# A fourth Strassen-type group in the first up block of the later MLP quarters, with new homes for its operand buffers and a smaller DMA scratch

A Trainium2 kernel in raw Bass, reviewed for correctness before it was run.

## The reference

~~~python
import math
import jax, jax.numpy as jnp
from jax import lax
import numpy as np
D_MODEL = 2048
BATCH = 1
SEQ = 256
DEPTH = 1
EPS = 1e-6
BLOCK_Q = 128
CONV_WIDTH = D_MODEL // 2
CONV_GROUPS = 8
CONV_TAPS = 3
FOX_HEAD_DIM = 128
FOX_HEADS = (D_MODEL // 2) // FOX_HEAD_DIM
FOX_WIDTH = FOX_HEADS * FOX_HEAD_DIM
MEM_TOKENS = 256
MEM_HEADS = 4
MEM_HEAD_DIM = (D_MODEL // 2) // MEM_HEADS
MEM_WIDTH = MEM_HEADS * MEM_HEAD_DIM
N_BRANCHES = 3
D_FF = 4 * D_MODEL
IN_COLS = 3 * CONV_WIDTH + 3 * FOX_WIDTH + FOX_HEADS + MEM_WIDTH + N_BRANCHES * D_MODEL
kernel_name = "hybrid_gated_conv_fox_memxattn_block"
def _rms(x, g):
    xf = x.astype(jnp.float32)
    y = xf * lax.rsqrt(jnp.mean(xf * xf, axis=-1, keepdims=True) + EPS)
    return (y * g.astype(jnp.float32)).astype(x.dtype)
def _causal_dwconv(u, w):
    s = u.shape[1]
    up = jnp.pad(u, ((0, 0), (CONV_TAPS - 1, 0), (0, 0)))
    y = w[0] * up[:, 0:s]
    for i in range(1, CONV_TAPS):
        y = y + w[i] * up[:, i:i + s]
    return y
def _forgetting_attention(q, k, v, log_f):
    b, s, h, d = q.shape
    nb = s // BLOCK_Q
    c = jnp.cumsum(log_f, axis=1).transpose(0, 2, 1)
    qh = q.transpose(0, 2, 1, 3)
    kh = k.transpose(0, 2, 1, 3)
    vh = v.transpose(0, 2, 1, 3)
    q_blocks = qh.reshape(b, h, nb, BLOCK_Q, d).transpose(2, 0, 1, 3, 4)
    c_blocks = c.reshape(b, h, nb, BLOCK_Q).transpose(2, 0, 1, 3)
    pos_blocks = jnp.arange(s).reshape(nb, BLOCK_Q)
    kpos = jnp.arange(s)
    scale = 1.0 / math.sqrt(d)
    def one_block(args):
        qb, cb, pb = args
        logits = jnp.einsum('bhqd,bhkd->bhqk', qb, kh,
                            preferred_element_type=jnp.float32) * scale
        logits = logits + (cb[..., None] - c[:, :, None, :])
        logits = jnp.where(pb[:, None] >= kpos[None, :], logits, -jnp.inf)
        p = jax.nn.softmax(logits, axis=-1)
        return jnp.einsum('bhqk,bhkd->bhqd', p.astype(vh.dtype), vh)
    out = lax.map(one_block, (q_blocks, c_blocks, pos_blocks))
    return out.transpose(1, 0, 3, 2, 4).reshape(b, s, h * d)
def _memory_attention(qm, mem, mem_norm_g, w_mem_kv, mem_q_g, mem_k_g):
    b, s, _, _ = qm.shape
    m = mem.shape[1]
    kv = _rms(mem, mem_norm_g) @ w_mem_kv
    km = kv[..., :MEM_WIDTH].reshape(b, m, MEM_HEADS, MEM_HEAD_DIM)
    vm = kv[..., MEM_WIDTH:].reshape(b, m, MEM_HEADS, MEM_HEAD_DIM)
    qm = _rms(qm, mem_q_g)
    km = _rms(km, mem_k_g)
    logits = jnp.einsum('bshd,bmhd->bhsm', qm, km,
                        preferred_element_type=jnp.float32) / math.sqrt(MEM_HEAD_DIM)
    p = jax.nn.softmax(logits, axis=-1)
    out = jnp.einsum('bhsm,bmhd->bshd', p.astype(vm.dtype), vm)
    return out.reshape(b, s, MEM_WIDTH)
def setup_inputs(seed: int = 0) -> dict:
    key = jax.random.key(seed)
    ks = jax.random.split(key, 20)
    f32 = jnp.float32
    def nrm(k, shape, fan_in):
        return jax.random.normal(k, shape, f32) * (fan_in ** -0.5)
    def gain(k, n):
        return 1.0 + 0.02 * jax.random.normal(k, (n,), f32)
    return {
        "x": jax.random.normal(ks[0], (BATCH, SEQ, D_MODEL), f32),
        "mem": jax.random.normal(ks[1], (BATCH, MEM_TOKENS, D_MODEL), f32),
        "norm1_g": gain(ks[2], D_MODEL),
        "w_in": nrm(ks[3], (D_MODEL, IN_COLS), D_MODEL),
        "b_f": jax.random.uniform(ks[4], (FOX_HEADS,), f32, minval=1.0, maxval=4.0),
        "conv_w": nrm(ks[5], (CONV_TAPS, CONV_WIDTH), CONV_TAPS),
        "fox_q_g": gain(ks[6], FOX_HEAD_DIM),
        "fox_k_g": gain(ks[7], FOX_HEAD_DIM),
        "mem_norm_g": gain(ks[8], D_MODEL),
        "w_mem_kv": nrm(ks[9], (D_MODEL, 2 * MEM_WIDTH), D_MODEL),
        "mem_q_g": gain(ks[10], MEM_HEAD_DIM),
        "mem_k_g": gain(ks[11], MEM_HEAD_DIM),
        "w_conv_out": nrm(ks[12], (CONV_WIDTH, D_MODEL), CONV_WIDTH),
        "w_fox_out": nrm(ks[13], (FOX_WIDTH, D_MODEL), FOX_WIDTH),
        "w_mem_out": nrm(ks[14], (MEM_WIDTH, D_MODEL), MEM_WIDTH),
        "w_out": nrm(ks[15], (D_MODEL, D_MODEL), D_MODEL),
        "norm2_g": gain(ks[16], D_MODEL),
        "w_up": nrm(ks[17], (D_MODEL, D_FF), D_MODEL),
        "w_down": nrm(ks[18], (D_FF, D_MODEL), D_FF),
    }
def reference(x, mem, norm1_g, w_in, b_f, conv_w, fox_q_g, fox_k_g, mem_norm_g,
              w_mem_kv, mem_q_g, mem_k_g, w_conv_out, w_fox_out, w_mem_out,
              w_out, norm2_g, w_up, w_down):
    b, s, _ = x.shape
    for _layer in range(DEPTH):
        h = _rms(x, norm1_g)
        proj = h @ w_in
        o = 0
        conv_bg = proj[..., o:o + CONV_WIDTH]; o += CONV_WIDTH
        conv_cg = proj[..., o:o + CONV_WIDTH]; o += CONV_WIDTH
        conv_v = proj[..., o:o + CONV_WIDTH]; o += CONV_WIDTH
        fq = proj[..., o:o + FOX_WIDTH]; o += FOX_WIDTH
        fk = proj[..., o:o + FOX_WIDTH]; o += FOX_WIDTH
        fv = proj[..., o:o + FOX_WIDTH]; o += FOX_WIDTH
        f_logit = proj[..., o:o + FOX_HEADS]; o += FOX_HEADS
        mq = proj[..., o:o + MEM_WIDTH]; o += MEM_WIDTH
        gate_logit = proj[..., o:o + N_BRANCHES * D_MODEL]
        y_conv = conv_bg * _causal_dwconv(conv_cg * conv_v, conv_w)
        o_conv = y_conv @ w_conv_out
        fq = _rms(fq.reshape(b, s, FOX_HEADS, FOX_HEAD_DIM), fox_q_g)
        fk = _rms(fk.reshape(b, s, FOX_HEADS, FOX_HEAD_DIM), fox_k_g)
        fv = fv.reshape(b, s, FOX_HEADS, FOX_HEAD_DIM)
        log_f = jax.nn.log_sigmoid(f_logit.astype(jnp.float32) + b_f.astype(jnp.float32))
        o_fox = _forgetting_attention(fq, fk, fv, log_f) @ w_fox_out
        mq = mq.reshape(b, s, MEM_HEADS, MEM_HEAD_DIM)
        o_mem = _memory_attention(mq, mem, mem_norm_g, w_mem_kv, mem_q_g, mem_k_g) @ w_mem_out
        g = jax.nn.sigmoid(gate_logit).reshape(b, s, N_BRANCHES, D_MODEL)
        merged = g[:, :, 0] * o_conv + g[:, :, 1] * o_fox + g[:, :, 2] * o_mem
        x = x + merged @ w_out
        h2 = _rms(x, norm2_g)
        x = x + jnp.square(jax.nn.relu(h2 @ w_up)) @ w_down
    return x
_drawn_inputs = setup_inputs
def setup_inputs(seed=0):
    import zlib
    import numpy as np
    out = dict(_drawn_inputs(seed))
    spreads = {}
    factors = {'norm1_g': 2.925,
     'fox_q_g': 27.696,
     'fox_k_g': 32.698,
     'mem_norm_g': 8.0,
     'mem_q_g': 8.0,
     'mem_k_g': 8.0,
     'norm2_g': 13.016}
    for name, (base, spread) in spreads.items():
        noise = np.random.default_rng([zlib.crc32(name.encode()), seed]).standard_normal(out[name].shape)
        drawn = base * np.exp(spread * noise) if base else spread * noise
        out[name] = __import__('jax').numpy.asarray(drawn.astype(out[name].dtype))
    for name, factor in factors.items():
        out[name] = (out[name] * factor).astype(out[name].dtype)
    return out
~~~

## The kernel before

This version passed the check below.

Parts that the change does not touch are left out, as marked.

~~~python
from contextlib import ExitStack
import concourse.bass as bass
from concourse import mybir
F32 = mybir.dt.float32
F32R = mybir.dt.float32r
BF16 = mybir.dt.bfloat16
ALU = mybir.AluOpType
ACT = mybir.ActivationFunctionType
AX_X = mybir.AxisListType.X
P = 128
D = 2048
TOK = 2
KT = D // P
CW = D // 2
EPS = 1e-6
NEG = -1e30
FH, MH = 8, 4
D_FF = 4 * D
COLS = 512
PK = 2
WARM = 60
HALVES = 3
PPB = KT // PK
HALF = PPB // 2
RING = 4
C_CONV_B, C_CONV_C, C_CONV_V = 0, CW, 2 * CW
C_FQ, C_FK, C_FV = 3 * CW, 4 * CW, 5 * CW
C_F = 6 * CW
C_MQ = C_F + FH
C_GATE = C_MQ + CW
NBC = CW // COLS
NBD = D // COLS
B_KV = 0
B_MQ = B_KV + NBD
B_FQ = B_MQ + NBC
B_FK = B_FQ + NBC
B_FV = B_FK + NBC
B_CC = B_FV + NBC
B_CV = B_CC + NBC
B_CB = B_CV + NBC
B_GATE = B_CB + NBC
B_PROJ = B_GATE + 3 * NBD
B_WO = B_PROJ + 3 * NBD
B_FF = B_WO + NBD
QUARTERS = D_FF // D
B_END = B_FF + 2 * NBD * QUARTERS
# ... lines 47 to 63 left out
G_MK = 0
G_MQ = G_MK + MH
G_FQ = G_MQ + MH
G_FK = G_FQ + FH // 2
G_CONV = G_FK + FH // 2
G_MERGED = G_CONV + CW // P
G_X2 = G_MERGED + 2 * NBD
G_FF = G_X2 + 2 * NBD
def tr_bank(g):
    return (6, 4, 5, 7)[g] if g < G_MQ else g if g < G_FQ else 7 if g < G_CONV else 4 + g % 4 if g < G_X2 else 6 + g % 2
HEAD_SLOTS = [64 + 8 * h for h in range(MH)] + [96 + 3 * h for h in range(FH + 2)]
MK_SLOT, MQ_SLOT, FQ_SLOT, FK_SLOT = 28, 60, 76, 92
X_AT = 16
F_SLOT = first(B_MQ)
CONV_SLOT = first(B_GATE) + 2
STRAIGHT = 2
CONV_STEP = 2
def merged_end(j):
    return end(B_PROJ + 3 * j + 2)
def taken_at(b):
    return 18 + b if b < 2 else end(b) + 3
ORDER_4_7, ORDER_3_5_7, ORDER_1_4_7 = (0, 1, 2, 4, 3, 5, 6, 7), (0, 1, 2, 3, 4, 5, 6, 7), (0, 3, 1, 2, 5, 4, 6, 7)
DOWN_3_5_7, DOWN_2_4_6 = (0, 2, 3, 1, 4, 5, 6, 7), (0, 2, 1, 3, 5, 4, 7, 6)
FIRST_QUARTER = ((ORDER_3_5_7, (3, 5, 7)), (ORDER_3_5_7, (3, 5, 7)), (DOWN_3_5_7, (3, 5, 7)), (DOWN_2_4_6, (2, 4, 6)))
LATER_QUARTER = ((ORDER_1_4_7, (1, 4, 7)),) + FIRST_QUARTER[1:]
UP_K, DOWN_K = (3, 5, 7), (1, 5, 7)
def k_order(q, blk):
    return (LATER_QUARTER if q else FIRST_QUARTER)[blk][0]
def fast_at(q, blk):
    return (LATER_QUARTER if q else FIRST_QUARTER)[blk][1]
GROUPS = KT // PK
WIDE = 2 * COLS
FF_BLOCKS = 2 * D // WIDE
UPS = D // WIDE
FF_PIECES = FF_BLOCKS * 2 * GROUPS
C22, C12, C21, C11, P5, P6, P7, P1 = range(8)
S_1, S_2, S_3, S_4 = range(4)
T_1, T_3, T_2, T_4 = range(4)
GATE_FAST = (2, 4, 6)
SCRATCH = 4096
LATE_BANKS = (1, 2)
GATE_BLOCKS = 1 + (B_PROJ - B_GATE - STRAIGHT) // 2
def gate_piece(jb, at=0):
    return first(B_GATE + STRAIGHT if jb else B_CB) + 2 * (GROUPS * max(0, jb - 1) + at)
def in_cb(n):
    return first(B_CB) <= n < first(B_GATE)
def gate_index(jb, at):
    return len(GATE_FAST) * jb + GATE_FAST.index(at)
def gate_before(jb, at):
    return max(gate_piece(b, a) for b in range(jb + 1) for a in GATE_FAST if (b, a) < (jb, at))
def ff_piece(q, blk=0, at=0):
    return first(B_FF) + FF_PIECES * q + 2 * (GROUPS * blk + at)
def added(number):
    return sum(divmod(m, FF_BLOCKS)[1] >= UPS for m in range(number))
def ff_place(n):
# ... lines 119 to 141 left out
R_FQ = R_CW + 3 * (CW // P)
R_FK = R_FQ + 1
R_MQ = R_FK + 1
R_MK = R_MQ + 2
R_WF = R_MK + 2
WF_WIDE = 2 * FH
R_BF = R_WF + KT * FH
R_ALL = R_BF + FH
def out_chunk(k):
    return FH + 2 * k if k < MH else k - MH
MEM_T_PARTS = (1, 1, 1, 1, 2, 2, 4, 4)
MEM_SPANS = ((0, 256), (256, 512))
FOX_SPANS = ((0, P), (P, 3 * P))
# ... lines 155 to 163 left out
def build(nc, t, out):
    ctx = ExitStack()
    with ctx:
        def sb(name, shape, dt):
            return ctx.enter_context(nc.sbuf_tensor(name, shape, dt))
        def two_views(name_a, shape_a, dt_a, name_b, shape_b, dt_b):
            with ExitStack() as once:
                a = once.enter_context(nc.sbuf_tensor(name_a, shape_a, dt_a))
            return a, sb(name_b, shape_b, dt_b)
        def sem(name):
            return ctx.enter_context(nc.semaphore(name))
        raw_all = sb("raw", [P, RING, PK * COLS], F32)
        whi_all = sb("whi", [P, RING, PK * COLS], F32R)
        wlo_all = sb("wlo", [P, RING, PK * COLS], F32R)
        raw, whi, wlo = [[w[:, i, :].rearrange("p (k n) -> p k n", k=PK) for i in range(RING)]
                         for w in (raw_all, whi_all, wlo_all)]
        lhs_a = sb("lhs_a", [P, 2, KT, TOK * P], F32R)
        lhs_b = sb("lhs_b", [P, 2, KT, TOK * P], F32R)
        with ExitStack() as mlp_only:
            comb = mlp_only.enter_context(nc.sbuf_tensor("comb", [P, 5, COLS], F32))
            s_raw = mlp_only.enter_context(nc.sbuf_tensor("s_raw", [P, 4, P], F32))
            a_raw = mlp_only.enter_context(nc.sbuf_tensor("a_raw", [P, 4, P], F32))
        y_parts, conv = two_views("y_parts", [P, 2, CW // P, TOK * P], F32R,
                                  "conv", [P, 2, CW // P, TOK * P], F32)
        with ExitStack() as mlp_only:
            def mlp(name, shape, dt):
                return mlp_only.enter_context(nc.sbuf_tensor(name, shape, dt))
            t_raw = mlp("t_raw", [P, 4, COLS], F32)
            t_hi = mlp("t_hi", [P, 4, COLS], F32R)
            t_lo = mlp("t_lo", [P, 4, COLS], F32R)
            s_up_two = mlp("s_up", [P, 2, len(UP_K) - 1, 4, P], F32R)
            s_down_two = mlp("s_down", [P, 2, len(DOWN_K) - 1, 4, P], F32R)
            raw_f_a = mlp("raw_f_a", [P, 2 * PK, COLS], F32)
        with ExitStack() as memory_only:
            parts_r = memory_only.enter_context(nc.sbuf_tensor("wide_parts", [P, 3 * D * TOK], F32R))
        pool_f = sb("wide", [P, 3 * D * TOK], F32)
        act_parts = lhs_a
        with ExitStack() as gates_only:
            def for_gates(name, shape, dt):
                return gates_only.enter_context(nc.sbuf_tensor(name, shape, dt))
            gs_two = for_gates("gs_parts", [P, 2, len(GATE_FAST) - 1, 4, P], F32R)
            gt_hi = for_gates("gt_hi", [P, 4, COLS], F32R)
        with ExitStack() as gates_only:
            gates_only.enter_context(nc.sbuf_tensor("gs_parts_again", [P, 2, len(GATE_FAST) - 1, 4, P], F32R))
            ga_raw = gates_only.enter_context(nc.sbuf_tensor("ga_raw", [P, 4, P], F32))
            gs_raw = gates_only.enter_context(nc.sbuf_tensor("gs_raw", [P, 4, P], F32))
            p_parts = gates_only.enter_context(nc.sbuf_tensor("p_parts", [P, 2, 512], F32R))
# ... lines 211 to 214 left out
        with ExitStack() as gates_only:
            gt_raw_a = gates_only.enter_context(nc.sbuf_tensor("gt_raw_a", [P, 2, COLS], F32))
        with ExitStack() as gates_only:
            gt_lo_a = gates_only.enter_context(nc.sbuf_tensor("gt_lo_a", [P, 2, COLS], F32R))
        wf_parts, stage = two_views("wf_parts", [P, WF_WIDE * KT + P], F32R,
                                    "stage", [P, TOK, COLS], F32)
        with ExitStack() as gates_only:
            gt_raw_b = gates_only.enter_context(nc.sbuf_tensor("gt_raw_b", [P, 2, COLS], F32))
        with ExitStack() as gates_only:
            gt_lo_b = gates_only.enter_context(nc.sbuf_tensor("gt_lo_b", [P, 2, COLS], F32R))
        sel, junk = two_views("sel", [P, FH, P], F32R, "junk", [P, TOK * COLS], F32)
        with ExitStack() as mlp_only:
            s_up_third = mlp_only.enter_context(nc.sbuf_tensor("s_up_third", [P, 2, 4, P], F32R))
        prob = sb("prob", [P, 520], F32)
        prob_t = sb("prob_t", [P, 512], F32)
        ident = sb("ident", [P, P], F32)
        ident_h = sb("ident_h", [P, P], BF16)
        decay = sb("decay", [P, TOK * P], F32R)
        mask = sb("mask", [P, P], BF16)
        col = sb("col", [P, R_ALL], F32)
        sm = sb("sm", [P, 240], F32)
        room = iter(range(sm.shape[1]))
        def small(n):
            at = [next(room) for _ in range(n)][0]
            return sm[:, at:at + n]
        q_sb = pool_f[:, 0:2048]
        k_sb = pool_f[:, 2048:4096]
        v_sb = pool_f[:, 4096:6144].rearrange("p (t n) -> p t n", t=TOK)
        mq_sb = pool_f[:, 6144:8192]
        mk_sb = pool_f[:, 8192:10240]
        mv_sb = pool_f[:, 10240:12288].rearrange("p (t n) -> p t n", t=TOK)
        lo_at = [y_parts[:, i, :, :].rearrange("p c m -> p (c m)") for i in range(2)]
        mq_parts = [parts_r[:, 6144:8192], lo_at[0]]
        mk_parts = [parts_r[:, 8192:10240], lo_at[1]]
        mv_parts = [v.rearrange("p (t n) -> p t n", t=TOK)
                    for v in (lhs_b[:, 0, 0:FH, :].rearrange("p c m -> p (c m)"), parts_r[:, 10240:12288])]
        raw_t = pool_f[:, 0:4096].rearrange("p (k m) -> p k m", k=KT)
        mem_sb = pool_f[:, 4096:8192].rearrange("p (t n) -> p t n", t=TOK)
        gates = pool_f[:, :].rearrange("p (t n) -> p t n", t=TOK)
        gt_raw = [gt_raw_a[:], gt_raw_b[:]]
        s_up = [s_up_two[:, :, 0], s_up_third[:], s_up_two[:, :, 1]]
        s_downs = [s_down_two[:, :, 0], s_down_third[:], s_down_two[:, :, 1]]
        wf_raw, b_f = col[:, R_WF:R_BF], col[:, R_BF:R_ALL]
        u_pad, tap_sum, y_sb = prob[:, 0:2 + TOK * P], prob_t[:, 0:256], prob_t[:, 256:512]
        upto = stage[:, 1, 0:TOK * P]
        nlf_cols = stage[:, 1, TOK * P:2 * TOK * P].rearrange("p (t n) -> p t n", t=TOK)
        f_rows, f_sum = prob[:, 0:TOK * P], prob[:, TOK * P:TOK * P + FH]
        warm = prob[:, 0:P // 2]
        conv_u = conv[:, 0, :, :].rearrange("p c m -> p (c m)")
        conv_b = conv[:, 1, :, :].rearrange("p c m -> p (c m)")
        r_mem, r_x, r_2 = small(2), small(2), small(2)
        ss_mem, ss_x, ss_2 = small(2), small(2), small(8)
        ss_k8, ss_q8 = small(16), small(16)
# ... lines 268 to 275 left out
        bank_all = ctx.enter_context(nc.psum_tensor("bank", [P, 8, 512], F32))
# ... lines 277 to 367 left out
        def _(sp):
            def load(n, src):
                if n >= RING:
                    sp.wait_ge(lo_ready, n - RING + 1)
                sp.dma_start(raw[n % RING], src).then_inc(landed[n % RING], 16)
            def load_block(b):
                for k in range(0, KT if not B_PROJ <= b < B_WO else CW // P, PK):
                    load(first(b) + k // PK, source(b)[:, k:k + PK, :])
            def load_mem_t(c):
                s = slice(sum(MEM_T_PARTS[:c]), sum(MEM_T_PARTS[:c + 1]))
                sp.dma_start(raw_t[:, s, :], mem_t_dram[:, s, :]).then_inc(mem_t_landed[c], 16)
            def load_half(n, side):
                landing = landed[n] if side else half_landed[n]
                sp.dma_start(raw[n][:, side, :], w_kv[:, n, COLS * side:COLS * (side + 1)]).then_inc(landing, 16)
            load_half(0, 0)
            load_mem_t(0)
            sp.dma_start(col[:], t["cols"]).then_inc(col_landed, 16)
            load_half(0, 1)
            for n in range(1, first(B_MQ)):
# ... lines 387 to 395 left out
                if n < KT:
                    if n >= RING:
                        sp.wait_ge(lo_ready, n - RING + 1)
                    sp.dma_start(raw_all[:, n % RING:n % RING + 1, :],
                                 w_kv[:, n:n + 1, 0:WIDE]).then_inc(landed[n % RING], 16)
# ... lines 401 to 403 left out
                if n in (7, 9):
                    tok = (n - 7) // 2
                    sp.dma_start(mem_sb[:, tok, :], mem_dram[:, tok, :]).then_inc(mem_landed[tok], 16)
                if n in (12, 15, 18, 21):
                    c = (n - 12) // 3
                    s = slice(4 * c, 4 * (c + 1))
                    sp.dma_start(raw_t[:, s, :], x_t_dram[:, s, :]).then_inc(x_t_landed[c], 16)
                if n in (17, 19):
                    tok = (n - 17) // 2
                    sp.wait_ge(squares, tok + 1)
                    sp.dma_start(mem_sb[:, tok, :], x_dram[:, tok, :]).then_inc(x_landed[tok], 16)
            def load_wide(jb):
                for at in range(GROUPS):
# ... lines 417 to 426 left out
            for b in range(B_PROJ, B_FF):
                load_block(b)
                if b == B_PROJ + 1:
                    sp.wait_ge(piece_used, first(B_PROJ))
                    for tok in range(TOK):
                        sp.dma_start(x_sb[:, tok, :], x_dram[:, tok, :]).then_inc(x_again[tok], 16)
            def load_ff(n, src):
                if is_fast(n):
                    if freed_by(n) < 0:
                        sp.wait_ge(merged_ready, NBD)
                    else:
                        sp.wait_ge(lo_ready, freed_by(n) + 1)
                    f = fast_index(*ff_place(n)[:3])
                    sp.dma_start(raw_f[f % 2].rearrange("p (k s) n -> p k (s n)", k=PK), src
                                 ).then_inc(fast_landed[f % 2], 16)
                    return
                sp.wait_ge(lo_ready, freed_by(n) + 1)
                slot = plain(n) % RING
                sp.dma_start(raw[slot], src).then_inc(landed[slot], 16)
            for quarter in range(QUARTERS):
                for n in load_order(quarter):
                    q, blk, at, side = ff_place(n)
                    pair = k_order(q, blk)[at]
                    k = slice(PK * pair, PK * (pair + 1))
                    c = WIDE * (blk % UPS) + COLS * side
                    if is_fast(n) and side:
                        continue
                    width = WIDE if is_fast(n) else COLS
                    if blk < UPS:
                        load_ff(n, w_up[:, k, D * q + c:D * q + c + width])
                    else:
                        load_ff(n, w_down[q, :, k, c:c + width])
            for c in range(NBD - 1):
                sp.wait_ge(x_added, 32 * added(FF_BLOCKS * QUARTERS - 1))
                sp.wait_ge(ff_done, 2 * FF_BLOCKS * (QUARTERS - 1) + 2 * UPS + c + 1)
                sp.dma_start(out_dram[:, :, COLS * c:COLS * (c + 1)],
                             x_sb[:, :, COLS * c:COLS * (c + 1)]).then_inc(stored, 16)
            for tok in range(TOK):
                sp.wait_ge(tail_ready, tok + 1)
                sp.dma_start(out_dram[:, tok, D - COLS:D],
                             x_sb[:, tok, D - COLS:D]).then_inc(stored, 16)
            sp.wait_ge(stored, 16 * (NBD - 1 + TOK))
        @block.gpsimd
        def _(pool):
            pool.memset(ident[:], 0.0).then_inc(zeroed, 1)
            pool.memset(ident_h[:], 0.0).then_inc(zeroed, 1)
            pool.memset(upto, 1.0).then_inc(zeroed, 1)
            pool.memset(mask[:], 0.0).then_inc(zeroed, 1)
            pool.wait_ge(zeroed, 4)
            for m in (ident, ident_h):
                pool.affine_select(out=m[:], in_=m[:], compare_op=ALU.not_equal, fill=1.0, base=0,
                                   pattern=[[-1, P]], channel_multiplier=1).then_inc(consts, 1)
            pool.affine_select(out=upto[:, 0:P], in_=upto[:, 0:P], compare_op=ALU.is_ge, fill=0.0,
                               base=0, pattern=[[1, P]], channel_multiplier=-1).then_inc(consts, 1)
            pool.affine_select(out=mask[:], in_=mask[:], compare_op=ALU.is_ge, fill=NEG, base=0,
                               pattern=[[-1, P]], channel_multiplier=1).then_inc(consts, 1)
            pool.wait_ge(normed, 4)
            row = [ident[:, at:at + FH].unsqueeze(2).to_broadcast([P, FH, P]) for at in (0, 32)]
            pool.tensor_tensor(sel[:], row[0], row[1], ALU.add).then_inc(sel_ready, 1)
            for number in range(FF_BLOCKS * QUARTERS - 1):
                blk = number % FF_BLOCKS
                if blk < UPS:
                    continue
                for side in range(2):
                    c = WIDE * (blk - UPS) + COLS * side
                    pool.wait_ge(ff_done, 2 * number + side + 1)
                    pool.dma_start(x_sb[:, :, c:c + COLS], halves[side],
                                   accum_op=ALU.add).then_inc(x_added, 16)
        @block.scalar
        def _(act):
            def split(n):
                slot = plain(n) % RING
                act.wait_ge(landed[slot], 16 * (plain(n) // RING + 1))
                if n >= RING:
                    act.wait_ge(piece_used, n - RING + 1)
                act.activation(whi[n % RING], raw[slot], ACT.Copy).then_inc(hi_ready, 1)
            def empty(b, outs, scale, func=ACT.Copy):
                act.wait_ge(piece_used, max(end(b) + 1, KT))
                for tok in range(TOK):
                    src = bank[banks_of(b)[tok]]
                    if len(outs[tok].shape) == 3:
                        src = src.rearrange("p (c n) -> p c n", n=P)
                    last = act.activation(outs[tok], src, func, scale=scale[:, tok:tok + 1])
# ... lines 510 to 719 left out
            def a_copy(bk, gain=None):
# ... lines 721 to 725 left out
                last.then_inc(a_copied, 1)
            def s_hi(i, dst):
                act.wait_ge(s_made, 4 * (i + 1))
                act.activation(dst[:, 0], s_raw[:], ACT.Copy).then_inc(s_hi_ready, 1)
# ... lines 730 to 742 left out
            def wo_events(n):
                for j in range(NBD):
# ... lines 745 to 753 left out
                    for a in range(2):
                        if n == e + 6 + a:
                            g, pair = G_X2 + 2 * j + a, 2 * j + a
                            if pair in UP_K:
                                act.wait_ge(tr_made, g + 1)
                                if UP_K.index(pair):
                                    act.wait_ge(s_made, 4 * UP_K.index(pair))
                                a_copy(tr_bank(g), R_N2 + PK * pair)
                            operand_hi(g, lhs_b, PK * pair, R_N2)
# ... lines 763 to 777 left out
            def quarter(q):
                def upper(blk, at, sides=(0, 1)):
                    for side in sides:
                        split(ff_piece(q, blk, at) + side)
# ... lines 782 to 787 left out
                def fast(blk, at):
                    n = ff_piece(q, blk, at)
                    fast_upper(n, fast_index(q, blk, at))
                    if q == 0:
                        for side in range(2):
                            wo_events(n + side)
                def t_hi_of(blk, at):
                    before = [n for n in range(ff_piece(0), ff_piece(q, blk, at)) if is_fast(n)]
                    t_upper(fast_index(q, blk, at), before[-1] if before else None)
# ... lines 797 to 801 left out
                    if number:
                        act.wait_ge(ff_done, 2 * number)
                    act.activation(comb[:, 3, :], bank[P1], ACT.Copy).then_inc(p1_copied, 1)
                def c_copy(blk, side):
                    pq, pblk, number = block_of_sums(blk)
                    if GROUPS - 1 in fast_at(pq, pblk):
                        act.wait_ge(c_made, 2 * last_fast(pq, pblk) + 1 + side)
                    else:
                        act.wait_ge(piece_used, ff_piece(q, blk) - 1 + side)
                    if number:
                        act.wait_ge(ff_done, 2 * number)
                    if added(number):
                        act.wait_ge(x_added, 32 * added(number))
                    act.wait_ge(tr_made, G_FF + GROUPS * pq + 4 * min(pblk, UPS))
                    act.activation(halves[side], bank_all[:, 2 * side:2 * side + 2, :], ACT.Copy).then_inc(c_out, 1)
                def relu_square(blk, side):
                    at = FF_BLOCKS * q + blk - 1
                    z, count = halves[side], 2 * (UPS * q + blk - 1) + side + 1
                    if q == 0 and blk == 1 and side == 0:
                        act.wait_ge(norm2_ready, 1)
                    act.wait_ge(ff_done, 2 * at + side + 1)
                    for tok in range(TOK):
                        act.activation(z[:, tok, :], z[:, tok, :], ACT.Relu,
                                       scale=r_2[:, tok:tok + 1]).then_inc(relu_ready, 1)
                    act.wait_ge(relu_ready, TOK * count)
                    act.activation(z, z, ACT.Square).then_inc(sq_ready, 1)
                def act_hi(blk, side):
                    for a in range(2):
                        pair = 4 * (blk - 1) + 2 * side + a
                        g = G_FF + GROUPS * q + pair
                        if pair in DOWN_K:
                            act.wait_ge(tr_made, g + 1)
                            act.wait_ge(s_made, 4 * (len(UP_K) + len(DOWN_K) * q + DOWN_K.index(pair)))
                            a_copy(4 + 2 * side + a)
                        plain_hi(g, PK * pair, act_parts, bk=4 + 2 * side + a)
                upper(0, 0)
                if q:
                    t_hi_of(0, 1)
                    c_copy(0, 0)
                    c_copy(0, 1)
                    fast(0, 1)
                    upper(0, 2)
                    upper(0, 3)
                    fast(0, 4)
                    t_hi_of(0, 4)
                    upper(0, 5)
                    upper(0, 6)
                    fast(0, 7)
                    t_hi_of(0, 7)
                else:
                    upper(0, 1)
                    t_hi_of(0, 3)
                    upper(0, 2)
                    fast(0, 3)
                    upper(0, 4)
                    fast(0, 5)
                    t_hi_of(0, 5)
                    upper(0, 6)
                    s_hi(2, s_up[2])
                    fast(0, 7)
                    t_hi_of(0, 7)
                down_sums = len(UP_K) + len(DOWN_K) * q
                upper(1, 0)
                c_copy(1, 0)
                c_copy(1, 1)
                p1_copy((q, 0, FF_BLOCKS * q))
                upper(1, 1)
                t_hi_of(1, 3)
                upper(1, 2)
                relu_square(1, 0)
                relu_square(1, 1)
# ... lines 873 to 920 left out
        def _(dve):
# ... lines 922 to 970 left out
            def head_squares(b, region, c, dst):
# ... lines 972 to 974 left out
                step(dve.tensor_reduce(dst, junk[:].rearrange("p (c n) -> p c n", n=P), AX_X, ALU.add))
            def scale_heads(region, r, halves):
                v = region.rearrange("p (h a t n) -> p a t h n", a=halves, t=TOK, n=P)
                r = r.rearrange("p (h t) -> p t h", t=TOK)
# ... lines 979 to 1023 left out
            def gate_sums(jb, at):
# ... lines 1025 to 1033 left out
                dve.wait_ge(gt_made, 3 * f + 1)
                dve.tensor_tensor(gt_raw[1][:, 0, :], gt_raw[0][:, 1, :], b[:, 1, :], ALU.add).then_inc(gt_made, 1)
                dve.wait_ge(gt_made, 3 * f + 2)
                dve.tensor_tensor(gt_raw[1][:, 1, :], b[:, 3, :], gt_raw[1][:, 0, :],
# ... lines 1038 to 1050 left out
            def gate_combine(jb, part):
# ... lines 1052 to 1054 left out
                if part == 0:
                    dve.wait_ge(gate_p1, jb + 1)
                    dve.wait_ge(gate_fast_made, 3 * f + 2)
                    dve.tensor_tensor(left[1], p6, right[1], ALU.add).then_inc(gate_combined, 1)
                if part == 1:
                    dve.wait_ge(gate_fast_made, 3 * f + 3)
                    dve.wait_ge(gate_combined, 4 * jb + 1)
                    dve.tensor_tensor(right[0], p7, left[1], ALU.add).then_inc(gate_combined, 1)
                if part == 2:
                    dve.wait_ge(piece_used, gate_piece(jb, GATE_FAST[-1]) + 2)
# ... lines 1065 to 1067 left out
            def gate_sum(jb, side):
# ... lines 1069 to 1073 left out
                else:
                    v = conv_b.rearrange("p (c t n) -> p t c n", t=TOK, n=P)[:, :, 4 * side:4 * side + 4, :]
                    src = src.rearrange("p t (c n) -> p t c n", n=P)
                dve.tensor_tensor(v, src, v, ALU.add).then_inc(gate_summed, 1)
            dve.memset(warm, 1.0).then_inc(warm_ready, 1)
            for n in range(first(B_GATE + STRAIGHT)):
# ... lines 1080 to 1166 left out
                for u in range(len(GATE_FAST)):
                    if n == 34 + 6 * u:
                        a21, a11, a22, a12 = [ga_raw[:, c, :] for c in range(4)]
                        s1, s2, s3, s4 = [gs_raw[:, c, :] for c in range(4)]
                        dve.wait_ge(ga_copied, u + 1)
                        dve.tensor_tensor(s1, a21, a22, ALU.add).then_inc(gs_made, 1)
                        dve.tensor_tensor(s3, a11, a21, ALU.subtract).then_inc(gs_made, 1)
                        dve.wait_ge(gs_made, 4 * u + 1)
# ... lines 1175 to 1202 left out
                if n == F_SLOT + 8:
                    dve.wait_ge(exp_ready, 1)
                    dve.tensor_scalar(z_exp, z_exp, 1.0, None, ALU.add).then_inc(one_more, 1)
                if n == F_SLOT + 9:
                    step(dve.memset(nlf_cols, 0.0))
                    dve.wait_ge(log_ready, 1)
                    a, c = [v.rearrange("p (t h) -> p t h", t=TOK) for v in (z_neg, z_abs)]
                    for at in (0, 32):
                        dve.scalar_tensor_tensor(nlf_cols[:, :, at:at + FH], a, 0.0, c, ALU.max,
                                                 ALU.add).then_inc(nlf_ready, 1)
                if n == F_SLOT + 15:
                    dve.wait_ge(decay_hi, 1)
# ... lines 1215 to 1284 left out
            def add_to_x(b, j):
# ... lines 1286 to 1291 left out
                last.then_inc(dve_emptied, 1)
            def s_sums(i):
                a21, a11, a22, a12 = [a_raw[:, c, :] for c in range(4)]
                s1, s2, s3, s4 = [s_raw[:, c, :] for c in range(4)]
                dve.wait_ge(a_copied, i + 1)
                if i:
                    dve.wait_ge(s_lo_ready, i)
                dve.tensor_tensor(s1, a21, a22, ALU.add).then_inc(s_made, 1)
                dve.tensor_tensor(s3, a11, a21, ALU.subtract).then_inc(s_made, 1)
                dve.wait_ge(s_made, 4 * i + 1)
                dve.tensor_tensor(s2, s1, a11, ALU.subtract).then_inc(s_made, 1)
                dve.wait_ge(s_made, 4 * i + 3)
                dve.tensor_tensor(s4, a12, s2, ALU.subtract).then_inc(s_made, 1)
            def s_lo(i, dst):
                dve.wait_ge(s_hi_ready, i + 1)
                dve.tensor_tensor(dst[:, 1], s_raw[:], dst[:, 0].bitcast(F32),
                                  ALU.subtract).then_inc(s_lo_ready, 1)
            def t_sums(f):
# ... lines 1310 to 1316 left out
                dve.wait_ge(t_made, 3 * f + 1)
                dve.tensor_tensor(t_raw[:, T_2, :], t_raw[:, T_1, :], b22, ALU.add).then_inc(t_made, 1)
                dve.wait_ge(t_made, 3 * f + 2)
                dve.tensor_tensor(t_raw[:, T_4, :], b21, t_raw[:, T_2, :], ALU.subtract).then_inc(t_made, 1)
# ... lines 1321 to 1329 left out
            def combine(number, f, n_end, part):
                if part == 0:
                    dve.wait_ge(p1_copied, number + 1)
                    dve.wait_ge(p_made, 3 * f + 2)
                    dve.tensor_tensor(comb[:, 4, :], bank[P6], comb[:, 3, :], ALU.add).then_inc(combined, 1)
                if part == 1:
                    dve.wait_ge(p_made, 3 * f + 3)
                    dve.wait_ge(combined, 3 * number + 1)
                    dve.tensor_tensor(comb[:, 2, :], bank[P7], comb[:, 4, :], ALU.add).then_inc(combined, 1)
                if part == 2:
                    dve.wait_ge(piece_used, n_end + 1)
# ... lines 1341 to 1352 left out
            def result(at, side, dst):
                dve.wait_ge(c_out, 2 * at + side + 1)
                dve.tensor_tensor(dst, halves[side], comb[:, 2 * side:2 * side + 2, :],
                                  ALU.add).then_inc(ff_done, 1)
            def wo_events(n):
                for j in range(NBD):
# ... lines 1359 to 1408 left out
            def quarter(q):
                def lower(blk, at, sides=(0, 1)):
                    for side in sides:
                        split(ff_piece(q, blk, at) + side)
# ... lines 1413 to 1418 left out
                def fast(blk, at):
                    fast_lower(ff_piece(q, blk, at), fast_index(q, blk, at))
                    if q == 0:
                        for side in range(2):
                            wo_events(ff_piece(q, blk, at) + side)
                def t_of(blk, at):
                    t_sums(fast_index(q, blk, at))
                def t_lo_of(blk, at):
                    t_lower(fast_index(q, blk, at))
                def sums(sq, blk, *parts):
# ... lines 1429 to 1439 left out
                def down_result(dq, blk, side):
                    number = FF_BLOCKS * dq + blk
                    dve.wait_ge(combined, 3 * (number + 1))
                    result(number, side, halves[side])
                if q:
                    t_of(0, 1)
                left(0, 0)
                if q:
                    sums(q - 1, 3, 0, 1, 2)
                right(0, 0)
                if q:
                    t_lo_of(0, 1)
                    fast(0, 1)
                    left(0, 2)
                    right(0, 2)
                    down_result(q - 1, 3, 0)
                    down_result(q - 1, 3, 1)
                    lower(0, 3)
                    t_of(0, 4)
                    fast(0, 4)
                    t_lo_of(0, 4)
                    lower(0, 5)
                    t_of(0, 7)
                    lower(0, 6)
                    fast(0, 7)
                    t_lo_of(0, 7)
                else:
                    t_of(0, 3)
                    lower(0, 1)
                    lower(0, 2)
                    t_lo_of(0, 3)
                    fast(0, 3)
                    lower(0, 4)
                    t_of(0, 5)
                    fast(0, 5)
                    t_lo_of(0, 5)
                    s_sums(2)
                    lower(0, 6)
                    s_lo(2, s_up[2])
                    t_of(0, 7)
                    fast(0, 7)
                    t_lo_of(0, 7)
                down_sums = len(UP_K) + len(DOWN_K) * q
                lower(1, 0)
                t_of(1, 3)
                sums(q, 0, 0, 1)
                left(1, 1)
                sums(q, 0, 2)
                right(1, 1)
                up_result(0, 0)
                up_result(0, 1)
                lower(1, 2)
                t_lo_of(1, 3)
                act_lo(1, 0)
# ... lines 1494 to 1541 left out
                t_lo_of(3, 4)
                lower(3, 5)
                t_of(3, 6)
                down_result(q, 2, 0)
                fast(3, 6)
                down_result(q, 2, 1)
                t_lo_of(3, 6)
                lower(3, 7)
            for q in range(QUARTERS):
                quarter(q)
            last = FF_BLOCKS * QUARTERS - 1
            for part in range(3):
                combine(last, last_fast(QUARTERS - 1, FF_BLOCKS - 1),
                        ff_piece(QUARTERS - 1, FF_BLOCKS - 1, fast_at(QUARTERS - 1, FF_BLOCKS - 1)[-1]) + 1, part)
            dve.wait_ge(x_added, 32 * added(last))
            x_to_sums(last, UPS - 1)
            dve.wait_ge(x_in, 1)
            dve.wait_ge(piece_used, ff_piece(QUARTERS) - 1)
            dve.tensor_tensor(x_half(UPS - 1, 0), bank_all[:, 0:2, :], comb[:, 0:2, :],
                              ALU.add).then_inc(ff_done, 1)
            dve.wait_ge(piece_used, ff_piece(QUARTERS))
            for tok in range(TOK):
                dve.tensor_tensor(x_sb[:, tok, D - COLS:D], bank[2 + tok], comb[:, 2 + tok, :],
                                  ALU.add).then_inc(tail_ready, 1)
        @block.tensor
        def _(pe):
            def both_blocks(n):
# ... lines 1569 to 1651 left out
            def gate_group(jb, at):
# ... lines 1653 to 1661 left out
                def product(to, a, b):
# ... lines 1663 to 1666 left out
                    return ins
                pe.wait_ge(gs_lo_ready, len(GATE_FAST))
                pe.wait_ge(lo_ready, n + 2)
                product(C12, s4, b22)
# ... lines 1671 to 1884 left out
            for n in range(ff_piece(0), ff_piece(QUARTERS)):
# ... lines 1886 to 1888 left out
                if is_fast(n):
                    if number == 0:
# ... lines 1891 to 1893 left out
                        pe.wait_ge(tr_taken, G_X2 + k + 1)
                        pe.wait_ge(s_lo_ready, UP_K.index(k) + 1)
                    if side == 0:
                        continue
                    if blk == UPS:
                        pe.wait_ge(tr_taken, G_FF + GROUPS * q + k + 1)
                        pe.wait_ge(s_lo_ready, len(UP_K) + len(DOWN_K) * q + DOWN_K.index(k) + 1)
                    fast_group(n - 1, q, blk, at, lhs, sums[pairs.index(k)])
                    continue
# ... lines 1903 to 1920 left out
_INS = ["x", "mem", "x_t", "mem_t", "cols", "w_in", "w_mem_kv", "w_conv_out", "w_fox_out",
# ... lines 1922 to 1924 left out
def kernel(**inputs):
# ... lines 1926 to 1939 left out
    for name in _INS:
        a = np.ascontiguousarray(inputs[name])
        arrays[f"in_{name}"] = a
        aps[name] = nc.dram_tensor(f"in_{name}", a.shape, mybir.dt.from_np(a.dtype),
                                   kind="ExternalInput").ap()
    out = nc.dram_tensor("out", inputs["x"].shape, F32, kind="ExternalOutput").ap()
# ... lines 1946 to 1948 left out
~~~

## The change

The MLP replaces some eight-product K pairs by seven-product groups built from sums of sub-blocks. The change raises the first up block of quarters 1 to 3 from three such groups to four, at K pairs 1, 3, 5 and 7 in natural order, so the tensor engine does less work. The sums for pair 1 get a new buffer, `s_up_first`, in the space `a_raw` held beside `comb` and `s_raw`, and `a_raw` becomes a buffer of its own. The 2 KiB per partition this needs comes out of `SCRATCH`, and each accumulating store into `x_sb` is split by token so that it needs half the descriptors.

~~~diff
--- before.py
+++ after.py
@@ -81,13 +81,13 @@
 def merged_end(j):
     return end(B_PROJ + 3 * j + 2)
 def taken_at(b):
     return 18 + b if b < 2 else end(b) + 3
-ORDER_4_7, ORDER_3_5_7, ORDER_1_4_7 = (0, 1, 2, 4, 3, 5, 6, 7), (0, 1, 2, 3, 4, 5, 6, 7), (0, 3, 1, 2, 5, 4, 6, 7)
+IN_TURN = (0, 1, 2, 3, 4, 5, 6, 7)
 DOWN_3_5_7, DOWN_2_4_6 = (0, 2, 3, 1, 4, 5, 6, 7), (0, 2, 1, 3, 5, 4, 7, 6)
-FIRST_QUARTER = ((ORDER_3_5_7, (3, 5, 7)), (ORDER_3_5_7, (3, 5, 7)), (DOWN_3_5_7, (3, 5, 7)), (DOWN_2_4_6, (2, 4, 6)))
-LATER_QUARTER = ((ORDER_1_4_7, (1, 4, 7)),) + FIRST_QUARTER[1:]
-UP_K, DOWN_K = (3, 5, 7), (1, 5, 7)
+FIRST_QUARTER = ((IN_TURN, (3, 5, 7)), (IN_TURN, (3, 5, 7)), (DOWN_3_5_7, (3, 5, 7)), (DOWN_2_4_6, (2, 4, 6)))
+LATER_QUARTER = ((IN_TURN, (1, 3, 5, 7)),) + FIRST_QUARTER[1:]
+UP_K, DOWN_K = (1, 3, 5, 7), (1, 5, 7)
 def k_order(q, blk):
     return (LATER_QUARTER if q else FIRST_QUARTER)[blk][0]
 def fast_at(q, blk):
     return (LATER_QUARTER if q else FIRST_QUARTER)[blk][1]
@@ -99,9 +99,9 @@
 C22, C12, C21, C11, P5, P6, P7, P1 = range(8)
 S_1, S_2, S_3, S_4 = range(4)
 T_1, T_3, T_2, T_4 = range(4)
 GATE_FAST = (2, 4, 6)
-SCRATCH = 4096
+SCRATCH = 2048
 LATE_BANKS = (1, 2)
 GATE_BLOCKS = 1 + (B_PROJ - B_GATE - STRAIGHT) // 2
 def gate_piece(jb, at=0):
     return first(B_GATE + STRAIGHT if jb else B_CB) + 2 * (GROUPS * max(0, jb - 1) + at)
@@ -181,18 +181,18 @@
         lhs_b = sb("lhs_b", [P, 2, KT, TOK * P], F32R)
         with ExitStack() as mlp_only:
             comb = mlp_only.enter_context(nc.sbuf_tensor("comb", [P, 5, COLS], F32))
             s_raw = mlp_only.enter_context(nc.sbuf_tensor("s_raw", [P, 4, P], F32))
-            a_raw = mlp_only.enter_context(nc.sbuf_tensor("a_raw", [P, 4, P], F32))
+            s_up_first = mlp_only.enter_context(nc.sbuf_tensor("s_up_first", [P, 2, 4, P], F32R))
         y_parts, conv = two_views("y_parts", [P, 2, CW // P, TOK * P], F32R,
                                   "conv", [P, 2, CW // P, TOK * P], F32)
         with ExitStack() as mlp_only:
             def mlp(name, shape, dt):
                 return mlp_only.enter_context(nc.sbuf_tensor(name, shape, dt))
             t_raw = mlp("t_raw", [P, 4, COLS], F32)
             t_hi = mlp("t_hi", [P, 4, COLS], F32R)
             t_lo = mlp("t_lo", [P, 4, COLS], F32R)
-            s_up_two = mlp("s_up", [P, 2, len(UP_K) - 1, 4, P], F32R)
+            s_up_two = mlp("s_up", [P, 2, 2, 4, P], F32R)
             s_down_two = mlp("s_down", [P, 2, len(DOWN_K) - 1, 4, P], F32R)
             raw_f_a = mlp("raw_f_a", [P, 2 * PK, COLS], F32)
         with ExitStack() as memory_only:
             parts_r = memory_only.enter_context(nc.sbuf_tensor("wide_parts", [P, 3 * D * TOK], F32R))
@@ -224,8 +224,9 @@
             gt_lo_b = gates_only.enter_context(nc.sbuf_tensor("gt_lo_b", [P, 2, COLS], F32R))
         sel, junk = two_views("sel", [P, FH, P], F32R, "junk", [P, TOK * COLS], F32)
         with ExitStack() as mlp_only:
             s_up_third = mlp_only.enter_context(nc.sbuf_tensor("s_up_third", [P, 2, 4, P], F32R))
+        a_raw = sb("a_raw", [P, 4, P], F32)
         prob = sb("prob", [P, 520], F32)
         prob_t = sb("prob_t", [P, 512], F32)
         ident = sb("ident", [P, P], F32)
         ident_h = sb("ident_h", [P, P], BF16)
@@ -251,9 +252,9 @@
         raw_t = pool_f[:, 0:4096].rearrange("p (k m) -> p k m", k=KT)
         mem_sb = pool_f[:, 4096:8192].rearrange("p (t n) -> p t n", t=TOK)
         gates = pool_f[:, :].rearrange("p (t n) -> p t n", t=TOK)
         gt_raw = [gt_raw_a[:], gt_raw_b[:]]
-        s_up = [s_up_two[:, :, 0], s_up_third[:], s_up_two[:, :, 1]]
+        s_up = [s_up_first[:], s_up_two[:, :, 0], s_up_third[:], s_up_two[:, :, 1]]
         s_downs = [s_down_two[:, :, 0], s_down_third[:], s_down_two[:, :, 1]]
         wf_raw, b_f = col[:, R_WF:R_BF], col[:, R_BF:R_ALL]
         u_pad, tap_sum, y_sb = prob[:, 0:2 + TOK * P], prob_t[:, 0:256], prob_t[:, 256:512]
         upto = stage[:, 1, 0:TOK * P]
@@ -456,9 +457,9 @@
                         load_ff(n, w_up[:, k, D * q + c:D * q + c + width])
                     else:
                         load_ff(n, w_down[q, :, k, c:c + width])
             for c in range(NBD - 1):
-                sp.wait_ge(x_added, 32 * added(FF_BLOCKS * QUARTERS - 1))
+                sp.wait_ge(x_added, 32 * TOK * added(FF_BLOCKS * QUARTERS - 1))
                 sp.wait_ge(ff_done, 2 * FF_BLOCKS * (QUARTERS - 1) + 2 * UPS + c + 1)
                 sp.dma_start(out_dram[:, :, COLS * c:COLS * (c + 1)],
                              x_sb[:, :, COLS * c:COLS * (c + 1)]).then_inc(stored, 16)
             for tok in range(TOK):
@@ -489,10 +490,11 @@
                     continue
                 for side in range(2):
                     c = WIDE * (blk - UPS) + COLS * side
                     pool.wait_ge(ff_done, 2 * number + side + 1)
-                    pool.dma_start(x_sb[:, :, c:c + COLS], halves[side],
-                                   accum_op=ALU.add).then_inc(x_added, 16)
+                    for tok in range(TOK):
+                        pool.dma_start(x_sb[:, tok, c:c + COLS], halves[side][:, tok, :],
+                                       accum_op=ALU.add).then_inc(x_added, 16)
         @block.scalar
         def _(act):
             def split(n):
                 slot = plain(n) % RING
@@ -810,9 +812,9 @@
                         act.wait_ge(piece_used, ff_piece(q, blk) - 1 + side)
                     if number:
                         act.wait_ge(ff_done, 2 * number)
                     if added(number):
-                        act.wait_ge(x_added, 32 * added(number))
+                        act.wait_ge(x_added, 32 * TOK * added(number))
                     act.wait_ge(tr_made, G_FF + GROUPS * pq + 4 * min(pblk, UPS))
                     act.activation(halves[side], bank_all[:, 2 * side:2 * side + 2, :], ACT.Copy).then_inc(c_out, 1)
                 def relu_square(blk, side):
                     at = FF_BLOCKS * q + blk - 1
@@ -840,12 +842,13 @@
                     c_copy(0, 0)
                     c_copy(0, 1)
                     fast(0, 1)
                     upper(0, 2)
-                    upper(0, 3)
-                    fast(0, 4)
-                    t_hi_of(0, 4)
-                    upper(0, 5)
+                    fast(0, 3)
+                    t_hi_of(0, 3)
+                    upper(0, 4)
+                    fast(0, 5)
+                    t_hi_of(0, 5)
                     upper(0, 6)
                     fast(0, 7)
                     t_hi_of(0, 7)
                 else:
@@ -856,9 +859,9 @@
                     upper(0, 4)
                     fast(0, 5)
                     t_hi_of(0, 5)
                     upper(0, 6)
-                    s_hi(2, s_up[2])
+                    s_hi(3, s_up[3])
                     fast(0, 7)
                     t_hi_of(0, 7)
                 down_sums = len(UP_K) + len(DOWN_K) * q
                 upper(1, 0)
@@ -1451,17 +1454,19 @@
                     t_lo_of(0, 1)
                     fast(0, 1)
                     left(0, 2)
                     right(0, 2)
+                    t_of(0, 3)
                     down_result(q - 1, 3, 0)
+                    fast(0, 3)
+                    t_lo_of(0, 3)
                     down_result(q - 1, 3, 1)
-                    lower(0, 3)
-                    t_of(0, 4)
-                    fast(0, 4)
-                    t_lo_of(0, 4)
-                    lower(0, 5)
+                    lower(0, 4)
+                    t_of(0, 5)
+                    fast(0, 5)
+                    t_lo_of(0, 5)
+                    lower(0, 6)
                     t_of(0, 7)
-                    lower(0, 6)
                     fast(0, 7)
                     t_lo_of(0, 7)
                 else:
                     t_of(0, 3)
@@ -1472,11 +1477,11 @@
                     lower(0, 4)
                     t_of(0, 5)
                     fast(0, 5)
                     t_lo_of(0, 5)
-                    s_sums(2)
+                    s_sums(3)
                     lower(0, 6)
-                    s_lo(2, s_up[2])
+                    s_lo(3, s_up[3])
                     t_of(0, 7)
                     fast(0, 7)
                     t_lo_of(0, 7)
                 down_sums = len(UP_K) + len(DOWN_K) * q
@@ -1552,9 +1557,9 @@
             last = FF_BLOCKS * QUARTERS - 1
             for part in range(3):
                 combine(last, last_fast(QUARTERS - 1, FF_BLOCKS - 1),
                         ff_piece(QUARTERS - 1, FF_BLOCKS - 1, fast_at(QUARTERS - 1, FF_BLOCKS - 1)[-1]) + 1, part)
-            dve.wait_ge(x_added, 32 * added(last))
+            dve.wait_ge(x_added, 32 * TOK * added(last))
             x_to_sums(last, UPS - 1)
             dve.wait_ge(x_in, 1)
             dve.wait_ge(piece_used, ff_piece(QUARTERS) - 1)
             dve.tensor_tensor(x_half(UPS - 1, 0), bank_all[:, 0:2, :], comb[:, 0:2, :],
~~~

## The check

The check is the build for the chip, then a run in the instruction-level simulator with its race detector on. The run must end, and the outputs must be finite and agree with the reference within bounds. The ways it can end:

A. it passes
B. a data race: two accesses to the same memory (SBUF, PSUM or DRAM) that nothing orders, a PSUM bank conflict among them
C. a semaphore race: a wait that different increments can meet, or an increment or clear that is not ordered with a wait and can change what the wait sees
D. deadlock or hang: instructions wait on each other for ever, whether the build finds the cycle, the simulator stops, or the run times out
E. NaN or inf turns up in an output or on the way
F. wrong values: finite, but they differ from the reference by more than the check allows
G. a read of memory that was never written or still holds another tile's data, or an access out of bounds
H. the build refuses the kernel: no space, an operand or instruction that the hardware rules do not allow, or a check of the builder such as low-precision accumulation
I. the chip stops the program with an error

## The review, before the run

**SBUF placement, the highest risk.** The kernel overlays buffers by leaving an `ExitStack`: the next `sbuf_tensor` takes the freed address. `two_views` depends on this.

- First overlay: `comb` 10240 B + `s_raw` 2048 B + `s_up_first` 4096 B = 16384 B, exactly the size of `y_parts`/`conv`. It fits.
- Second overlay: `t_raw`, `t_hi`, `t_lo` take 24 KiB and `s_up`, `s_down`, `raw_f_a` take 8 KiB each. That is 48 KiB, exactly `wide`. It is unchanged, because the literal 2 equals the old `len(UP_K) - 1`.
- `s_up_third`, 4096 B, is allocated after `junk` and released. Before the change the next allocations were `prob` (2080 B) and `prob_t` (2048 B), which appear only in earlier phases.
- Now `a_raw = sb("a_raw", [P, 4, P], F32)` stands directly after that block. It therefore gets the first 2048 B of `s_up_third`, which is exactly `s_up_third[:, 0]`, the high half of the sums.

**Lifetimes of that overlap.** `s_up[2]` is `s_up_third`, the sums of K pair 5. `s_hi(2, ...)` writes `dst[:, 0]` once, around the w_out phase. The tensor engine then reads it in up blocks 0 and 1 of all four quarters.

`a_copy` writes `a_raw` for pair 7 (index 3) after `s_made` reaches 12, and then three times per quarter for `DOWN_K`. With end `e` of the last w_out block, the pair 7 copy falls at `e + 7`, beside `fast(0, 3)` of quarter 0. That precedes the first use of `s_up[2]` at `fast(0, 5)`.

From that first use, the stationary high part of pair 5 holds raw sub-blocks of another pair while the low part belongs to the right sums. Every group on k = 5 in the up projection is wrong and finite. With `norm2_g` scaled by 13 and a squared relu, the output cannot hide it.

**Race or wrong values.**
- Tensor reads at (0,5) follow the pair 7 copy through the ACT, DVE and `lo_ready` chain.
- Tensor reads at (1,5) follow the pair 1 down copy, since `act_lo(1, 0)` comes after `act_hi(1, 0)`.
- The later down copies wait on `tr_made`, which follows the earlier tensor reads.
- The open pair is `s_lo(2)` on DVE, which reads `dst[:, 0]`, against the pair 7 `a_copy` on ACT. The copy waits for `s_made`, not `s_lo_ready`. It is ordered only if `s_lo(2)` sits early enough before the last w_out result or before piece `e + 4`. Those event lines are not shown. A usual lag of three or four pieces after `e(2) + 7` would order it.

**Semaphores.** Each down block adds 2 sides × 2 tokens × 16 = 64 to `x_added`, matching `32 * TOK`. The last wait is 64 × 7 = 448, and seven blocks are issued. `s_made`, `a_copied` and `s_lo_ready` shift consistently through `len(UP_K)` = 4, and `s_hi(3)`, `s_sums(3)` and `s_lo(3)` agree.

**Order in later quarters.** ACT and DVE both produce pieces 0, 1, 2, 3, 4, 5, 6, 7. `raw_f` for (0,3) is freed by (q-1,3,6) and for (0,5) by (0,1), both earlier in program order. `down_result(q - 1, 3, 1)` still precedes the next use of `comb`. No cycle is visible, provided that `fast_index` and the w_out events are generic.

**Early use of `s_raw` and `s_up_first`.** Pair 1 comes after w_out block 0, so all tensor reads of `y_parts` in the projection blocks are already done. Safe.

**DMA scratch.** The Trainium skill's DMA page says GpSimd descriptors live in an SBUF carveout. One token's store has 128 rows where the old one had 256, so half the scratch is proportional. `a_raw` adds exactly the 2048 B that `SCRATCH` gives up. The two token stores are disjoint.

**Numerics.** One more seven-product group per later quarter adds little rounding on its own.

**Least trusted place:** the position of `a_raw` right behind `s_up_third`.

Chances: A 6%, B 30%, C 1%, D 4%, E 1%, F 53%, G 1%, H 4%, I 0%.

Forecast: F

## The result

The version read memory that it had not written, or went out of bounds.

~~~text
RuntimeError: Attempt to read data for sbuf tensor s_up_third (id: 42) accessed memory that's potentially conflicting with
  - a_raw (line 168, 
~~~

## The repair

A later version passed the same check. Against the failing version:

~~~diff
--- before.py
+++ after.py
@@ -217,21 +217,21 @@
         with ExitStack() as gates_only:
             gt_lo_a = gates_only.enter_context(nc.sbuf_tensor("gt_lo_a", [P, 2, COLS], F32R))
         wf_parts, stage = two_views("wf_parts", [P, WF_WIDE * KT + P], F32R,
                                     "stage", [P, TOK, COLS], F32)
         with ExitStack() as gates_only:
             gt_raw_b = gates_only.enter_context(nc.sbuf_tensor("gt_raw_b", [P, 2, COLS], F32))
         with ExitStack() as gates_only:
             gt_lo_b = gates_only.enter_context(nc.sbuf_tensor("gt_lo_b", [P, 2, COLS], F32R))
         sel, junk = two_views("sel", [P, FH, P], F32R, "junk", [P, TOK * COLS], F32)
+        a_raw = sb("a_raw", [P, 4, P], F32)
         with ExitStack() as mlp_only:
             s_up_third = mlp_only.enter_context(nc.sbuf_tensor("s_up_third", [P, 2, 4, P], F32R))
-        a_raw = sb("a_raw", [P, 4, P], F32)
         prob = sb("prob", [P, 520], F32)
         prob_t = sb("prob_t", [P, 512], F32)
         ident = sb("ident", [P, P], F32)
         ident_h = sb("ident_h", [P, P], BF16)
         decay = sb("decay", [P, TOK * P], F32R)
         mask = sb("mask", [P, P], BF16)
         col = sb("col", [P, R_ALL], F32)
         sm = sb("sm", [P, 240], F32)
         room = iter(range(sm.shape[1]))
~~~

## Why

**The fault.** The change moves `a_raw` out of the first MLP overlay and allocates it at a place where the allocator hands it the address of a live buffer. These lines stand together in the failing version:

`with ExitStack() as mlp_only:`
`s_up_third = mlp_only.enter_context(nc.sbuf_tensor("s_up_third", [P, 2, 4, P], F32R))`
`a_raw = sb("a_raw", [P, 4, P], F32)`

Closing the `ExitStack` releases the address of `s_up_third`, and the next allocation takes it. `two_views` uses the same behaviour on purpose. `s_up_third` holds 2 × 4 × 128 × 4 = 4096 B per partition and `a_raw` holds 2048 B. So `a_raw` covers `s_up_third[:, 0]`, the high half of the sums.

Before the change the buffers behind the released space were `prob` (2080 B) and `prob_t` (2048 B). That version passed with the overlap. In the MLP, however, `a_raw` and `s_up_third` are live at the same time.

**How the message arises.** With `UP_K` = (1, 3, 5, 7), pair 5 has index 2, so its sums live in `s_up[2]`, which is `s_up_third[:]`. `s_hi` writes `dst[:, 0]` there. `a_copy` fills `a_raw` for pair 7, after `act.wait_ge(s_made, 4 * UP_K.index(pair))`, which is 12. It fills `a_raw` again for each pair of `DOWN_K` in every quarter, in `act_hi`.

The up blocks of all four quarters have position 5 in their fast positions, so the sums of pair 5 are needed again after `a_raw` has been rewritten. The simulator then finds a read of `s_up_third` in bytes last claimed by `a_raw`: "accessed memory that's potentially conflicting with - a_raw (line 168,". Line 168 is the `return` inside `sb`, where `a_raw` is allocated.

**The repair.** Its only edit moves `a_raw = sb("a_raw", [P, 4, P], F32)` above the `with` block that holds `s_up_third`. `a_raw` is entered in `ctx` and never released early, so it now has bytes of its own. The released space of `s_up_third` goes to `prob` and `prob_t` again: 4096 B over their 4128 B. The total space is the same.

This cures the fault rather than hiding it, because the two live buffers no longer share an address. Everything else in the change stayed as it was in the version that passed: the fourth group, `SCRATCH` at 2048, the stores split by token and the `32 * TOK` waits. None of these caused the failure.

**What is not settled.** The message does not name the reading instruction. It can be `s_lo`, which reads `dst[:, 0]` on the vector engine, or a product on the tensor engine. The slots of `s_hi(2)` and `s_lo(2)` lie in lines left out, so the first offending trip cannot be fixed. The text of the message is also cut after the line number.

## On a chip

It would do harm on a chip: the two tensors share physical bytes, so the high half of the pair 5 sums would be replaced by raw sub-blocks, and the up projection would come out finite and wrong. This rests on the code's allocation order and the overlap the tool reported; no chip run is shown.

## The review in hindsight

The review found the cause and chose another letter. Its decisive step was right: `a_raw` "gets the first 2048 B of `s_up_third`, which is exactly `s_up_third[:, 0]`", followed by the lifetimes that show both buffers live in the MLP.

The step that went wrong is the heading "Race or wrong values", which weighed only those two outcomes. The review had just written that "the stationary high part of pair 5 holds raw sub-blocks of another pair". That is a read through one tensor of bytes that another tensor now owns, which is case G itself. It assumed that the run would go on to the comparison, and gave G 1%.

Two separate `nc.sbuf_tensor` names on one address, with case G listing a read of memory that still holds another tile's data, pointed to a stop at such a read, before any output is stored. The worry about `s_lo(2)` against the pair 7 `a_copy` was left open fairly, since the slot of `s_lo(2)` is not printed.

## What to carry to other kernels

When buffers are overlaid by leaving a context early, the next allocation inherits the released address, so moving one allocation line can change which buffers alias. After any such move, list what now lies on each released range, with byte sizes, and compare the lifetimes of the pair. If two aliased tensors are live together, the simulator may stop at a read through the stale name, as it did here, before any values are compared.
